# A change to a kernel

A Trainium2 kernel in Tile for eight cores. Each change is traced through the code before it is run; then its result is given, and at the end why.

## The inputs

From the reference program:

~~~python
D_MODEL = 2048
BATCH = 1
SEQ = 1024
DEPTH = 1
GRID_W = 64
CTX_LEN = 256
D_MIX = D_MODEL
DIFF_HEADS = 8
DIFF_HEAD_DIM = 64
DIFF_V_DIM = 2 * DIFF_HEAD_DIM
ATT_W = DIFF_HEADS * DIFF_V_DIM
CONV_W = D_MIX - ATT_W
CONV_K = 31
Q_BLOCK = 128
ROPE_BASE = 10000.0
EPS = 1e-6
Q0 = 0
K0 = Q0 + DIFF_HEADS * 2 * DIFF_HEAD_DIM
V0 = K0 + DIFF_HEADS * 2 * DIFF_HEAD_DIM
GA0 = V0 + ATT_W
U0 = GA0 + ATT_W
GC0 = U0 + 2 * CONV_W
IN_W = GC0 + CONV_W
kernel_name = "hybrid_diffattn_conformer_dit_layer"
_drawn_inputs = setup_float32
def setup_float32(seed: int = 0) -> dict:
    key = jax.random.key(0)
    ks = jax.random.split(key, 24)
    f32 = jnp.float32
    nrm = lambda k, s, sc: (jax.random.normal(k, s, f32) * sc)
    d = DIFF_HEAD_DIM
    return {
        "x": nrm(ks[0], (BATCH, SEQ, D_MODEL), 1.0),
        "c": nrm(ks[1], (BATCH, D_MODEL), 1.0),
        "ctx": nrm(ks[2], (BATCH, CTX_LEN, D_MODEL), 1.0),
        "c_ctx": nrm(ks[3], (D_MODEL,), 1.0),
        "w_ada": nrm(ks[4], (DEPTH, D_MODEL, 3 * D_MODEL), 0.5 * D_MODEL ** -0.5),
        "b_ada": nrm(ks[5], (DEPTH, 3 * D_MODEL), 0.02),
        "norm_g": 1.0 + nrm(ks[6], (DEPTH, D_MODEL), 0.02),
        "w_in": nrm(ks[7], (DEPTH, D_MODEL, IN_W), D_MODEL ** -0.5),
        "q_norm_g": 1.0 + nrm(ks[8], (DEPTH, d), 0.02),
        "k_norm_g": 1.0 + nrm(ks[9], (DEPTH, d), 0.02),
        "lam_q1": nrm(ks[10], (DEPTH, d), 0.1),
        "lam_k1": nrm(ks[11], (DEPTH, d), 0.1),
        "lam_q2": nrm(ks[12], (DEPTH, d), 0.1),
        "lam_k2": nrm(ks[13], (DEPTH, d), 0.1),
        "sub_norm_g": 1.0 + nrm(ks[14], (DEPTH, DIFF_V_DIM), 0.02),
        "conv_w": nrm(ks[15], (DEPTH, CONV_K, CONV_W), CONV_K ** -0.5),
        "conv_b": nrm(ks[16], (DEPTH, CONV_W), 0.02),
        "conv_ln_g": 1.0 + nrm(ks[17], (DEPTH, CONV_W), 0.02),
        "conv_ln_b": nrm(ks[18], (DEPTH, CONV_W), 0.02),
        "w_out": nrm(ks[19], (DEPTH, D_MIX, D_MODEL), D_MIX ** -0.5),
    }
def setup_float32(seed=0):
    import zlib
    import numpy as np
    out = dict(_drawn_inputs(seed))
    spreads = {}
    factors = {'ctx': 3.704,
     'b_ada': 4.06,
     'norm_g': 8.0,
     'q_norm_g': 8.0,
     'k_norm_g': 8.0,
     'lam_q1': 64.0,
     'lam_k1': 5.545,
     'lam_q2': 64.0,
     'lam_k2': 49.32,
     'sub_norm_g': 30.56,
     'conv_b': 24.275,
     'conv_ln_g': 34.859,
     'conv_ln_b': 35.274}
    for name, (base, spread) in spreads.items():
        noise = np.random.default_rng([zlib.crc32(name.encode()), seed]).standard_normal(out[name].shape)
        drawn = base * np.exp(spread * noise) if base else spread * noise
        out[name] = __import__('jax').numpy.asarray(drawn.astype(out[name].dtype))
    for name, factor in factors.items():
        out[name] = (out[name] * factor).astype(out[name].dtype)
    return out
def setup_inputs():
    return {k: jnp.asarray(v).astype(jnp.bfloat16) for k, v in setup_float32(0).items()}
~~~

## The kernel

This version passes the check below.

~~~python
import math
import ml_dtypes
import numpy as np
from concourse import mybir, bass
BF = mybir.dt.bfloat16
F32 = mybir.dt.float32
ACTF = mybir.ActivationFunctionType
ALU = mybir.AluOpType
AX = mybir.AxisListType
GROUPS = [list(range(8))]
EPS = 1e-6
OSC = 2.0 ** -40
OCL = 2.0 ** 58
FMAX = 3.4028234663852886e38
def input_shard_spec():
    ax = ("core_a", "core_b", "hbm")
    return {"ctx": (None, ax, None)}
def _rope_tables():
    pos = np.arange(1024)
    row = (pos // 64).astype(np.float32)
    col = (pos % 64).astype(np.float32)
    inv = (10000.0 ** (-np.arange(16, dtype=np.float32) / 16)).astype(np.float32)
    ar = row[:, None] * inv
    ac = col[:, None] * inv
    ang = np.concatenate([ar, ar, ac, ac], axis=-1)
    cos = np.cos(ang)
    sin = np.sin(ang)
    sgn = np.where((np.arange(64) % 32) < 16, -1.0, 1.0).astype(np.float32)
    f = lambda a: np.ascontiguousarray(a.reshape(8, 128, 64).transpose(1, 0, 2)).astype(ml_dtypes.bfloat16)
    return f(cos), f(sin * sgn)
def kernel(tc, ins, outs):
    nc = tc.nc
    out = outs[0]
    sync = nc.sync
    pe, dve, act, pool = nc.tensor, nc.vector, nc.scalar, nc.gpsimd
    x, ctx, w_in, w_ada = ins["x"], ins["ctx"], ins["w_in"], ins["w_ada"]
    pid = nc.sync.partition_id()
    cosn, sinn = _rope_tables()
    ident_d = nc.inline_tensor(np.eye(128, dtype=np.float32).astype(ml_dtypes.bfloat16), name="c_ident")
    cos_d = nc.inline_tensor(cosn, name="c_cos")
    sin_d = nc.inline_tensor(sinn, name="c_sin")
    i4_d = nc.inline_tensor(np.tile(np.eye(32, dtype=np.float32), (4, 1)).astype(ml_dtypes.bfloat16), name="c_i4")
    from contextlib import ExitStack
    NOSYNC = mybir.DependencyInfo(mybir.DependencyClass.NoSync, mybir.DependencyReason.DATA)
    SYNC = mybir.DependencyInfo(mybir.DependencyClass.Sync, mybir.DependencyReason.DATA)
    with ExitStack() as es:
        sbp = es.enter_context(tc.sbuf_pool(name="sb", bufs=1))
        KB = 1024
        org = dict(base=0, early=94 * KB, late=94 * KB)
        org["pa"] = org["early"] + 33 * KB + 512
        org["pb"] = org["pa"] + 24 * KB
        org["atA"], org["atB"] = org["pa"], org["pb"]
        lim = dict(base=94 * KB, early=33 * KB + 512, late=33 * KB + 512, pa=24 * KB, pb=44 * KB, atA=24 * KB, atB=44 * KB)
        cur = {k: 0 for k in org}
        class Alloc:
            def tile(self, shape, dt, name, reg="base"):
                n = 4 if dt == F32 else 2
                for d in shape[1:]:
                    n *= d
                n = (n + 31) // 32 * 32
                o = org[reg] + cur[reg]
                cur[reg] += n
                assert cur[reg] <= lim[reg], (reg, name, cur[reg])
                return sbp.tile(shape, dt, name=name, offset=o)
        sb = Alloc()
        wk = es.enter_context(tc.sbuf_pool(name="wk", bufs=2))
        X = sb.tile([128, 24576], BF, name="X")
        xall = [X[:, j * 4096:(j + 1) * 4096].rearrange("p (r k t) -> p r k t", r=8, k=4) for j in range(4)]
        call = X[:, 16384:20480].rearrange("p (r k t) -> p r k t", r=8, k=16)
        oall = [X[:, t * 2048:(t + 1) * 2048].rearrange("p (r c) -> p r c", r=8) for t in range(8)]
        cvall = [X[:, 16384 + n * 4096:20480 + n * 4096].rearrange("p (r c) -> p r c", r=8) for n in range(2)]
        adag = [sb.tile([128, 8, 16], F32, name=f"adag{j}") for j in range(4)]
        stg = sb.tile([128, 8, 16], F32, name="stg")
        atall = [sb.tile([128, 8, 128], BF, name=f"atall{t}") for t in range(8)]
        shared = [t[:] for t in (X, *adag, stg, *atall)]
        NS = 5 + 4 + 1 + 2 + 8 + 8
        cc = es.enter_context(tc.collective(replica_groups=GROUPS, shared_outs=shared, sems=NS))
        sems = list(cc.sems)
        st_i = [0]
        def bcast(dst, src, pat="R p f -> S p R f"):
            s = sems[st_i[0]]
            st_i[0] += 1
            inc = cc.remote_dma_broadcast_einops(dst, src, remote_sem=s, repeat=pat)
            cc.wait_inc(s, inc, acquire=[dst])
        es.enter_context(tc.manual_schedule())
        mh = sb.tile([128, 16], F32, name="mh")
        dve.memset(mh[:], -0.5)
        warm = sb.tile([128, 1], F32, name="warm")
        act.activation(warm[:], mh[:, 0:1], ACTF.Tanh)
        xt = sb.tile([128, 2048], BF, name="xt", reg="early")
        ct = sb.tile([32, 2048], BF, name="ct", reg="early")
        wad = [sb.tile([128, 2, 2, 512], BF, name=f"wad{j}", reg="early") for j in range(4)]
        Ec = sb.tile([4, 128], BF, name="Ec")
        Eb = sb.tile([48, 128], BF, name="Eb")
        ident = sb.tile([128, 128], BF, name="ident")
        cosT = sb.tile([128, 8, 64], BF, name="cosT")
        sinT = sb.tile([128, 8, 64], BF, name="sinT")
        qg = sb.tile([128, 2, 64], BF, name="qg")
        sync.dma_start(out=xt[:, 0:1024], in_=x[0, bass.ds(pid * 128, 128), 0:1024])
        sync.dma_start(out=xt[:, 1024:2048], in_=x[0, bass.ds(pid * 128, 128), 1024:2048])
        act.dma_start(out=ident[:], in_=ident_d[:, :])
        act.dma_start(out=ct[:], in_=ctx[0, :, :])
        sync.dma_start(out=Ec[0:2, :], in_=ins["c"][0, bass.ds(pid * 256, 256)].rearrange("(k p) -> k p", p=128))
        sync.dma_start(out=Ec[2:4, :], in_=ins["c_ctx"][bass.ds(pid * 256, 256)].rearrange("(k p) -> k p", p=128))
        wav = w_ada[0, :, :].rearrange("r (h c) -> r h c", h=3)
        def load_wad(j):
            for k in range(2):
                sync.dma_start(out=wad[j][:, k, :, :], in_=wav[bass.ds(pid * 256 + k * 128, 128), 0:2, j * 512:(j + 1) * 512])
        load_wad(0)
        load_wad(1)
        sync.dma_start(out=Eb[0:32, :], in_=ins["b_ada"][0, 0:4096].rearrange("(t p) -> t p", p=128))
        sync.dma_start(out=Eb[32:48, :], in_=ins["norm_g"][0, :].rearrange("(t p) -> t p", p=128))
        sync.dma_start(out=cosT[:], in_=cos_d[:, :, :])
        sync.dma_start(out=sinT[:], in_=sin_d[:, :, :])
        sync.dma_start(out=qg[:, 0, :], in_=ins["q_norm_g"][0, :].partition_broadcast(128))
        sync.dma_start(out=qg[:, 1, :], in_=ins["k_norm_g"][0, :].partition_broadcast(128))
        ones1 = sb.tile([128, 128], BF, name="ones1")
        dve.memset(ones1[:], 1.0)
        def rsq(o, i, n):
            pool.tensor_tensor(o, i, mh[0:o.shape[0], 0:n], ALU.pow)
        pp_ = es.enter_context(tc.psum_pool(name="pp", bufs=1))
        A = [pp_.tile([128, 512], F32, name=f"A{t}", offset=t * 2048) for t in range(8)]
        if True:
            junk = sb.tile([128, 2048], BF, name="junk", reg="early")
            ssx = sb.tile([128, 8], F32, name="ssx")
            h0, h1 = slice(0, 1024), slice(1024, 2048)
            act.activation(junk[:, h0], xt[:, h0], ACTF.Square, accum_out=ssx[:, 0:1])
            dve.scalar_tensor_tensor(junk[:, h1], xt[:, h1], 1.0, xt[:, h1], ALU.mult, ALU.mult, accum_out=ssx[:, 1:2])
            dx = sb.tile([128, 128], BF, name="dx")
            dc = sb.tile([32, 32], BF, name="dc")
            def rstd(j, n_, d_):
                v = ssx[0:n_, 4 + j:5 + j]
                dve.tensor_scalar(v, ssx[0:n_, 2 * j:2 * j + 1], ssx[0:n_, 2 * j + 1:2 * j + 2], None, ALU.add)
                dve.tensor_scalar(v, v, 1.0 / 2048, EPS, ALU.mult, ALU.add)
                rsq(v, v, 1)
                dve.tensor_scalar(d_[:], ident[0:n_, 0:n_], v, None, ALU.mult)
            rstd(0, 128, dx)
            xg = sb.tile([128, 16, 128], BF, name="xg", reg="early")
            cg = sb.tile([128, 16, 32], BF, name="cg", reg="early")
            gates = []
            bc = lambda j: bcast(xall[j].rearrange("p r k t -> p r (k t)"), xg[:, j * 4:j * 4 + 4, :].rearrange("p k t -> p (k t)"))
            def xpose(j):
                for k in range(4):
                    kk = j * 4 + k
                    pe.matmul(A[j][:, k * 128:(k + 1) * 128], lhsT=xt[:, kk * 128:(kk + 1) * 128], rhs=dx[:], start=True, stop=True)
                ev = act.copy if j % 2 else dve.tensor_copy
                gates.append(ev(xg[:, j * 4:j * 4 + 4, :], A[j][:].rearrange("p (k t) -> p k t", k=4)))
            def cpose():
                for kk in range(16):
                    pe.matmul(A[4][:, kk * 32:kk * 32 + 32], lhsT=ct[:, kk * 128:(kk + 1) * 128], rhs=dc[:], start=True, stop=True)
                act.copy(cg[:], A[4][:].rearrange("p (k t) -> p k t", k=16))
            pE = A[5][:, 0:32].bitcast(BF)
            pe.transpose(pE[:, 0:4], Ec[:], ident[0:4, 0:4])
            ep = sb.tile([128, 52], F32, name="ep")
            cf = sb.tile([128, 8], F32, name="cf")
            ch = sb.tile([128, 2, 2], BF, name="ch")
            act.activation(cf[:, 0:4], pE[:, 0:4], ACTF.Tanh, scale=0.5)
            dve.tensor_scalar(cf[:, 4:8], pE[:, 0:4], 0.5, None, ALU.mult)
            dve.scalar_tensor_tensor(ch[:].rearrange("p s k -> p (s k)"), cf[:, 0:4], 1.0, cf[:, 4:8], ALU.add, ALU.mult)
            xpose(0)
            bc(0)
            adas = sb.tile([128, 4, 16], F32, name="adas")
            wvg = sb.tile([128, 16, 4, 128], BF, name="wvg", reg="pa")
            win = w_in[0, :, :].rearrange("(k p) (s c) -> p k s c", p=128, c=1024)
            def load_w(j, gate):
                for sgm in range(4):
                    ld = sync.dma_start(out=wvg[:, j * 4:j * 4 + 4, sgm, :], in_=win[:, j * 4:j * 4 + 4, sgm, bass.ds(pid * 128, 128)])
                    if sgm == 0:
                        tc.add_manual_dep(ld.ins, gate.ins.name, SYNC, reason="weights behind the exchange")
            def ada_part(j):
                pa_ = A[6 if j == 0 else 7][:, j * 64:j * 64 + 16]
                for h in range(2):
                    for i in range(4):
                        for k in range(2):
                            c0 = (h * 4 + i) * 2
                            pe.matmul(pa_[:, c0:c0 + 2], lhsT=wad[j][:, k, h, i * 128:(i + 1) * 128], rhs=ch[:, :, k],
                                      start=(k == 0), stop=(k == 1))
                e = dve.tensor_copy(adas[:, j, :], pa_)
                bcast(adag[j][:], adas[:, j, :])
                return e
            ada = sb.tile([128, 2, 16, 2], F32, name="ada")
            Am = sb.tile([128, 16, 2], F32, name="Am")
            def ada_fin(j):
                js = slice(4 * j, 4 * j + 4)
                dve.tensor_reduce(ada[:, :, js, :].rearrange("p h i s -> p h (i s)"), adag[j][:].rearrange("p r (h i) -> p h i r", h=2), AX.X, ALU.add)
                dve.tensor_tensor(ada[:, :, js, :], ada[:, :, js, :],
                                  ep[:, 0:32].rearrange("p (h k) -> p h k", h=2)[:, :, js].unsqueeze(3).to_broadcast([128, 2, 4, 2]), ALU.add)
                dve.scalar_tensor_tensor(Am[:, js, :], ada[:, 1, js, :], 1.0, ep[:, 32 + 4 * j:36 + 4 * j].unsqueeze(2).to_broadcast([128, 4, 2]), ALU.add, ALU.mult)
            load_w(0, gates[0])
            load_wad(2)
            e0 = ada_part(0)
            xpose(1)
            bc(1)
            load_w(1, e0)
            load_wad(3)
            e1 = ada_part(1)
            xpose(2)
            xpose(3)
            bc(2)
            load_w(2, e1)
            pE2 = A[5][:, 256:320].bitcast(BF)
            pe.transpose(pE2[:, 0:48], Eb[:], ident[0:48, 0:48])
            dve.tensor_copy(ep[:, 0:48], pE2[:, 0:48])
            act.activation(junk[0:32, h0], ct[:, h0], ACTF.Square, accum_out=ssx[0:32, 2:3])
            dve.scalar_tensor_tensor(junk[0:32, h1], ct[:, h1], 1.0, ct[:, h1], ALU.mult, ALU.mult, accum_out=ssx[0:32, 3:4])
            rstd(1, 32, dc)
            cpose()
            for i in range(8):
                pe.matmul(A[5][:], lhsT=ident[:], rhs=xt[:, 0:512], start=True, stop=True)
            dve.tensor_scalar(qg[:, 0, :], qg[:, 0, :], 0.125, None, ALU.mult)
            Cg = sb.tile([128, 8, 4, 64], BF, name="Cg")
            Sg = sb.tile([128, 8, 4, 64], BF, name="Sg")
            for i in range(2):
                g_ = qg[:, i, :]
                for m in range(2):
                    dve.tensor_tensor(Cg[:, :, 2 * i + m, :], cosT[:], g_.unsqueeze(1).to_broadcast([128, 8, 64]), ALU.mult)
                for h in range(2):
                    for gg in range(2):
                        so, sg_ = gg * 32 + h * 16, gg * 32 + (1 - h) * 16
                        dve.tensor_tensor(Sg[:, :, 2 * i, so:so + 16], sinT[:, :, so:so + 16],
                                          g_[:, sg_:sg_ + 16].unsqueeze(1).to_broadcast([128, 8, 16]), ALU.mult)
                dve.tensor_copy(Sg[:, :, 2 * i + 1, :], Sg[:, :, 2 * i, :])
            hT = sb.tile([128, 16, 1024], BF, name="hT", reg="pb")
            hc = sb.tile([128, 16, 256], BF, name="hc", reg="pa")
            kT = sb.tile([128, 1280], BF, name="kT")
            qz = [sb.tile([128, 1024], BF, name=f"qz{m}") for m in range(2)]
            dve.memset(qz[0][64:128, :], 0.0)
            dve.memset(qz[1][0:64, :], 0.0)
            def mods(j):
                ada_fin(j)
                for k in range(4 * j, 4 * j + 4):
                    dve.tensor_scalar(hT[:, k, :].rearrange("p (r t) -> p r t", r=8), xall[j][:, :, k - 4 * j, :],
                                      Am[:, k, 0:1], ada[:, 0, k, 0:1], ALU.mult, ALU.add)
            def mm1(t, k):
                pe.matmul(A[t][:], lhsT=hT[:, k, t * 128:(t + 1) * 128],
                          rhs=wvg[:, k, :, :].rearrange("p a b -> p (a b)"), start=(k == 0), stop=(k == 15))
            mods(0)
            e2 = None
            for k in range(4):
                for t in range(7):
                    mm1(t, k)
                if k == 1:
                    e2 = ada_part(2)
                    bc(3)
                    load_w(3, e2)
            subg = sb.tile([128, 128], BF, name="subg")
            sync.dma_start(out=subg[:], in_=ins["sub_norm_g"][0, :].partition_broadcast(128))
            lamt = sb.tile([128, 4, 64], BF, name="lamt")
            for i, n in enumerate(("lam_q1", "lam_k1", "lam_q2", "lam_k2")):
                sync.dma_start(out=lamt[:, i, :], in_=ins[n][0, :].partition_broadcast(128))
            W = {}
            for sgm, nm_ in ((5, "ug"), (4, "ua"), (6, "gc")):
                W[nm_] = sb.tile([128, 16, 128], BF, name=f"w_{nm_}", reg="pb")
                sync.dma_start(out=W[nm_][:], in_=win[:, :, sgm, bass.ds(pid * 128, 128)])
            ada_part(3)
            bcast(call.rearrange("p r k t -> p r (k t)"), cg[:].rearrange("p k t -> p (k t)"))
            mods(1)
            for k in range(4):
                mm1(7, k)
            for k in range(4, 8):
                for t in range(8):
                    mm1(t, k)
            mods(2)
            for k in range(8, 12):
                for t in range(8):
                    mm1(t, k)
            vt = sb.tile([128, 10, 128], BF, name="vt")
            G = sb.tile([128, 8, 128], BF, name="G", reg="late")
            rq = sb.tile([128, 8, 4], F32, name="rq")
            nrq = sb.tile([128, 8, 2], F32, name="nrq")
            def rstd4(p, n, dst):
                sq = wk.tile([128, 256], BF, name="sq")
                act.activation(sq[:, 0:n * 64], p[:, 0:n * 64], ACTF.Square, scale=0.125)
                dve.tensor_reduce(dst, sq[:, 0:n * 64].rearrange("p (a b) -> p a b", b=64), AX.X, ALU.add)
                pool.tensor_scalar(dst, dst, EPS, None, ALU.add)
                rsq(dst, dst, n)
            t3s = {}
            def postA(t):
                p = A[t]
                sq = wk.tile([128, 256], BF, name="sq")
                act.activation(sq[:], p[:, 0:256], ACTF.Square, scale=0.125)
                th = wk.tile([128, 128], BF, name="th")
                act.activation(th[:], p[:, 384:512], ACTF.Tanh, scale=0.5)
                t1 = wk.tile([128, 256], BF, name="t1")
                t2 = wk.tile([128, 256], BF, name="t2")
                t3 = wk.tile([128, 256], BF, name="t3")
                gt = wk.tile([128, 128], BF, name="gt")
                act.copy(vt[:, 2 + t, :], p[:, 256:384])
                dve.tensor_tensor(t1[:], p[:, 0:256], Cg[:, t, :, :].rearrange("p a b -> p (a b)"), ALU.mult)
                dst = rq[:, t, :]
                dve.tensor_reduce(dst, sq[:].rearrange("p (a b) -> p a b", b=64), AX.X, ALU.add)
                pool.tensor_scalar(dst, dst, EPS, None, ALU.add)
                rsq(dst, dst, 4)
                pv_ = p[:, 0:256].rearrange("p (g h i) -> p g h i", h=2, i=16)
                tv_ = t2[:].rearrange("p (g h i) -> p g h i", h=2, i=16)
                sv_ = Sg[:, t, :, :].rearrange("p a (g h i) -> p (a g) h i", h=2, i=16)
                for h in range(2):
                    dve.tensor_tensor(tv_[:, :, h, :], pv_[:, :, 1 - h, :], sv_[:, :, h, :], ALU.mult)
                dve.scalar_tensor_tensor(gt[:], th[:], 1.0, p[:, 384:512], ALU.add, ALU.mult)
                pool.tensor_tensor(G[:, t, :], gt[:], subg1[:], ALU.mult)
                dve.tensor_tensor(t3[:], t1[:], t2[:], ALU.add)
                for m in range(2):
                    sl = slice(128 + m * 64, 192 + m * 64)
                    dve.tensor_scalar(t3[:, sl], t3[:, sl], rq[:, t, 2 + m:3 + m], None, ALU.mult)
                t3s[t] = t3
            def postB(t):
                t3 = t3s[t]
                pT = A[t][:, 0:128].bitcast(BF)
                pe.transpose(pT[:, 0:128], t3[:, 0:128], ident[:])
                pe.transpose(pT[:, 128:256], t3[:, 128:256], ident[:])
                tsl = slice(t * 128, (t + 1) * 128)
                act.copy(qz[0][0:64, tsl], pT[0:64, 0:128])
                act.copy(qz[1][64:128, tsl], pT[64:128, 0:128])
                dve.tensor_copy(kT[:, 256 + t * 128:384 + t * 128], pT[:, 128:256])
            mods(3)
            for k in range(16):
                act.activation(hc[:, k, :].rearrange("p (r t) -> p r t", r=8), call[:, :, k, :], ACTF.Identity,
                               scale=Am[:, k, 1:2], bias=ada[:, 0, k, 1:2])
            subg1 = sb.tile([128, 128], BF, name="subg1")
            dve.tensor_scalar(subg1[:], subg[:], 0.4, None, ALU.mult)
            for t in range(8):
                for k in range(12, 16):
                    mm1(t, k)
                if t < 2:
                    postA(t)
                if t == 4:
                    postB(0)
                    postA(2)
                if t == 7:
                    postB(1)
                    postA(3)
        cnt = {"f": 0, "a": 0}
        def bank(b, nm_, shape=(128, 512), dt=F32, n=1):
            cnt[nm_] = cnt.get(nm_, 0) + 1
            return pp_.tile(list(shape), dt, name=f"{nm_}{cnt[nm_]}", offset=b * 2048)
        rot = [None]
        def pst(*a):
            if rot[0] is not None:
                b = rot[0]
                rot[0] = (b + 1) % 3
            else:
                b = 0
            return bank(b, "fb")
        def ab(shape=(128, 512), dt=F32):
            b = 1 + cnt["a"] % 2
            cnt["a"] += 1
            return bank(b, "ab", shape, dt)
        kks = {}
        def ctxA(t):
            p = pst()
            for k in range(16):
                pe.matmul(p[:, 0:256], lhsT=hc[:, k, t * 128:(t + 1) * 128],
                          rhs=wvg[:, k, 1:3, :].rearrange("p a b -> p (a b)"), start=(k == 0), stop=(k == 15))
            rk = wk.tile([128, 2], F32, name="rk")
            rstd4(p, 2, rk[:])
            act.copy(vt[:, t, :], p[:, 128:256])
            kk_ = wk.tile([128, 2, 64], BF, name="kk_")
            for m in range(2):
                dve.scalar_tensor_tensor(kk_[:, m, :], p[:, m * 64:(m + 1) * 64], rk[:, m:m + 1], qg[:, 1, :], ALU.mult, ALU.mult)
            kks[t] = kk_
        def ctxB(t):
            pT = bank(t, "cb", (128, 128), BF)
            pe.transpose(pT[:], kks[t][:].rearrange("p a b -> p (a b)"), ident[:])
            act.copy(kT[:, t * 128:(t + 1) * 128], pT[:])
        L = sb.tile([32, 128], BF, name="L")
        i4 = sb.tile([128, 32], BF, name="i4")
        bgt = sb.tile([1, 256], BF, name="bgt")
        for i, n in enumerate(("conv_b", "conv_ln_g", "conv_ln_b")):
            sync.dma_start(out=L[i:i + 1, :], in_=ins[n][0:1, bass.ds(pid * 128, 128)])
        sync.dma_start(out=L[3:19, :], in_=ins["c"][0, :].rearrange("(k p) -> k p", p=128))
        sync.dma_start(out=i4[:], in_=i4_d[:, :])
        sync.dma_start(out=bgt[:], in_=ins["b_ada"][:, bass.ds(pid * 256 + 4096, 256)])
        cwr = sb.tile([31, 128], BF, name="cwr")
        sync.dma_start(out=cwr[:], in_=ins["conv_w"][0, :, bass.ds(pid * 128, 128)])
        wgt = sb.tile([128, 16, 256], BF, name="wgt", reg="late")
        sync.dma_start(out=wgt[:], in_=w_ada[0, :, bass.ds(pid * 256 + 4096, 256)].rearrange("(k p) c -> p k c", p=128))
        def proj(seg, n):
            p = pst()
            for k in range(16):
                pe.matmul(p[:], lhsT=W[seg][:, k, :], rhs=hT[:, k, n * 512:n * 512 + 512], start=(k == 0), stop=(k == 15))
            return p
        yp = sb.tile([128, 1056], BF, name="yp", reg="late")
        dve.memset(yp[:, 0:15], 0.0)
        dve.memset(yp[:, 1039:1056], 0.0)
        Y4 = sb.tile([128, 4, 1052], BF, name="Y4", reg="late")
        cv = sb.tile([128, 1024], BF, name="cv", reg="late")
        cq = sb.tile([128, 1024], BF, name="cq", reg="late")
        gcs = sb.tile([128, 1024], BF, name="gcs", reg="late")
        cvT = sb.tile([128, 1024], BF, name="cvT", reg="late")
        sts = sb.tile([128, 16], F32, name="sts")
        st = sb.tile([128, 16], F32, name="st")
        mr = sb.tile([128, 16], F32, name="mr")
        v8 = sb.tile([128, 8], F32, name="v8")
        mhi = sb.tile([128, 16], BF, name="mhi")
        mlo = sb.tile([128, 16], BF, name="mlo")
        gate = sb.tile([128, 256], BF, name="gate", reg="late")
        sgs = {}
        def ug(n):
            pg = proj("ug", n)
            sgs[n] = wk.tile([128, 512], BF, name="sg")
            act.activation(sgs[n][:], pg[:], ACTF.Tanh, scale=0.5)
        def ua(n):
            pa_ = proj("ua", n)
            sg = sgs[n]
            dve.scalar_tensor_tensor(yp[:, 15 + n * 512:15 + n * 512 + 512], sg[:], 1.0, pa_[:], ALU.add, ALU.mult)
        def shuffle():
            for g in range(4):
                for s_ in range(4):
                    sync.dma_start(out=Y4[s_ * 32:(s_ + 1) * 32, g, :], in_=yp[g * 32:(g + 1) * 32, s_:s_ + 1052])
        def conv(n):
            p = pst()
            for j in range(8):
                for g in range(4):
                    pe.matmul(p[g * 32:(g + 1) * 32, :], lhsT=DW[:, g * 8 + j, :], rhs=Y4[:, g, n * 512 + 4 * j:n * 512 + 4 * j + 512],
                              start=(j == 0), stop=(j == 7), tile_position=(0, g * 32))
            sl = slice(n * 512, n * 512 + 512)
            act.activation(cv[:, sl], p[:], ACTF.Identity, bias=lc[:, 0:1])
            act.activation(cq[:, sl], p[:], ACTF.Square, bias=lc[:, 0:1])
        def stats():
            p = pst()
            for t in range(8):
                pe.matmul(p[:, t:t + 1], lhsT=cv[:, t * 128:(t + 1) * 128], rhs=ones1[:, 0:1], start=True, stop=True)
                pe.matmul(p[:, 8 + t:9 + t], lhsT=cq[:, t * 128:(t + 1) * 128], rhs=ones1[:, 0:1], start=True, stop=True)
            dve.tensor_copy(sts[:], p[:, 0:16])
            bcast(stg[:], sts[:])
        def gconv(n):
            p = proj("gc", n)
            sg = wk.tile([128, 512], BF, name="sg")
            act.activation(sg[:], p[:], ACTF.Tanh, scale=0.5)
            dve.scalar_tensor_tensor(gcs[:, n * 512:n * 512 + 512], sg[:], 1.0, p[:], ALU.add, ALU.mult)
        def lnstat():
            dve.tensor_reduce(st[:], stg[:].rearrange("p r t -> p t r"), AX.X, ALU.add)
            dve.tensor_scalar(st[:], st[:], 1.0 / 1024, None, ALU.mult)
            dve.tensor_tensor(v8[:], st[:, 0:8], st[:, 0:8], ALU.mult)
            dve.tensor_tensor(v8[:], st[:, 8:16], v8[:], ALU.subtract)
            dve.tensor_scalar(v8[:], v8[:], 0.0, EPS, ALU.max, ALU.add)
            rsq(mr[:, 8:16], v8[:], 8)
            dve.tensor_tensor(mr[:, 0:8], st[:, 0:8], mr[:, 8:16], ALU.mult)
            dve.tensor_copy(mhi[:], mr[:])
            dve.tensor_tensor(mlo[:], mr[:], mhi[:], ALU.subtract)
        def lnorm(n):
            sl = slice(n * 512, n * 512 + 512)
            for c0, op in ((8, ALU.mult), (0, ALU.subtract)):
                pp2 = pst()
                for i in range(4):
                    c = c0 + n * 4 + i
                    o = pp2[:, i * 128:(i + 1) * 128]
                    pe.matmul(o, lhsT=mhi[:, c:c + 1].to_broadcast([128, 128]), rhs=ident[:], start=True, stop=False)
                    pe.matmul(o, lhsT=mlo[:, c:c + 1].to_broadcast([128, 128]), rhs=ident[:], start=False, stop=True)
                dve.tensor_tensor(cq[:, sl], (cv if c0 else cq)[:, sl], pp2[:], op)
            th = wk.tile([128, 512], BF, name="sg")
            act.activation(th[:], cq[:, sl], ACTF.Tanh, scale=cvf[:, 0:1], bias=cvf[:, 1:2])
            ln = wk.tile([128, 512], BF, name="ln")
            dve.tensor_scalar(ln[:], cq[:, sl], cvf[:, 2:3], cvf[:, 3:4], ALU.mult, ALU.add)
            dve.scalar_tensor_tensor(ln[:], th[:], 1.0, ln[:], ALU.add, ALU.mult)
            dve.tensor_tensor(cvT[:, sl], ln[:], gcs[:, sl], ALU.mult)
            bcast(cvall[n], cvT[:, sl])
        def gatef():
            ct16 = sb.tile([128, 16], F32, name="ct16")
            act.activation(ct16[:], lc[:, 3:19], ACTF.Tanh, scale=0.5)
            c16h = sb.tile([128, 16], F32, name="c16h")
            dve.tensor_scalar(c16h[:], lc[:, 3:19], 0.5, None, ALU.mult)
            sc16 = sb.tile([128, 16], BF, name="sc16")
            dve.scalar_tensor_tensor(sc16[:], ct16[:], 1.0, c16h[:], ALU.add, ALU.mult)
            pgt = pst()
            for k in range(16):
                pe.matmul(pgt[:, 0:256], lhsT=sc16[:, k:k + 1].to_broadcast([128, 128]), rhs=wgt[:, k, :], start=(k == 0), stop=False)
            pe.matmul(pgt[:, 0:256], lhsT=ones1[0:1, :], rhs=bgt[:], start=False, stop=True)
            act.copy(gate[:], pgt[:, 0:256])
        wout = sb.tile([128, 16, 256], BF, name="wout", reg="atB")
        xres = sb.tile([128, 8, 256], BF, name="xres", reg="atB")
        def late_loads():
            sync.dma_start(out=wout[:], in_=ins["w_out"][0, :, bass.ds(pid * 256, 256)].rearrange("(k p) c -> p k c", p=128))
            sync.dma_start(out=xres[:], in_=x[0, :, bass.ds(pid * 256, 256)].rearrange("(t p) c -> p t c", p=128))
        Pt = [[sb.tile([128, 1280], BF, name=f"P{i}{m}", reg="atA") for m in range(2)] for i in range(2)]
        dgb = [sb.tile([128, 2, 128], BF, name=f"dg{i}", reg="atA") for i in range(2)]
        ocb = [sb.tile([128, 128], F32, name=f"oc{i}", reg="atA") for i in range(2)]
        aTb = [sb.tile([128, 10, 128], BF, name=f"aT{i}", reg="atA") for i in range(2)]
        vidx = m1off = [2, 3, 4, 5, 6, 7, 8, 9, 0, 1]
        S = bank(3, "S", (128, 2560))
        nms, dns, rs_, ats = {}, {}, {}, {}
        def scorex(t, m):
            b = (0, 1536)[m]
            for n in range(2):
                pe.matmul(S[:, b + n * 512:b + n * 512 + 512], lhsT=qz[m][:, t * 128:(t + 1) * 128],
                          rhs=kT[:, 256 + n * 512:768 + n * 512], start=True, stop=True)
        def scorec(t):
            for m in range(2):
                pe.matmul(S[:, 1024 + m * 256:1280 + m * 256], lhsT=qz[m][:, t * 128:(t + 1) * 128], rhs=kT[:, 0:256], start=True, stop=True)
        def smaxx(t, m):
            if m == 0:
                nms[t] = wk.tile([128, 6], F32, name="nm")
                dns[t] = wk.tile([128, 2], F32, name="dn")
            b = (0, 1536)[m]
            dve.tensor_reduce(nms[t][:, m:m + 1], S[:, b:b + 1024], AX.X, ALU.max)
        def smaxc(t):
            dve.tensor_reduce(nms[t][:, 2:4], S[:, 1024:1536].rearrange("p (m k) -> p m k", m=2), AX.X, ALU.max)
        def smaxf(t, m):
            nm = nms[t]
            dve.tensor_scalar(nm[:, 4 + m:5 + m], nm[:, m:m + 1], nm[:, 2 + m:3 + m], nrq[:, t, m:m + 1], ALU.max, ALU.mult)
        def sexp(t, m):
            act.activation(Pt[t % 2][m][:], S[:, m * 1280:(m + 1) * 1280], ACTF.Exp, scale=rq[:, t, m:m + 1],
                           bias=nms[t][:, 4 + m:5 + m], accum_out=dns[t][:, m:m + 1])
        def diags(t):
            r = wk.tile([128, 2], F32, name="r")
            dve.reciprocal(r[:], dns[t][:])
            sc2 = wk.tile([128, 2], F32, name="sc2")
            dve.tensor_tensor(sc2[:], r[:], lamv[:], ALU.mult)
            for m in range(2):
                dve.tensor_scalar(dgb[t % 2][:, m, :], ident[:], sc2[:, m:m + 1], None, ALU.mult)
        def aTg(t, g):
            nb = 4 if g < 2 else 2
            pt = ab()
            P, dg = Pt[t % 2], dgb[t % 2]
            for i in range(nb):
                b = g * 4 + i
                b1 = m1off[b]
                o = pt[:, i * 128:(i + 1) * 128]
                pe.matmul(o, lhsT=P[0][:, b * 128:(b + 1) * 128], rhs=dg[:, 0, :], start=True, stop=False)
                pe.matmul(o, lhsT=P[1][:, b1 * 128:(b1 + 1) * 128], rhs=dg[:, 1, :], start=False, stop=True)
            dst = aTb[t % 2][:, g * 4:g * 4 + nb, :].rearrange("p a b -> p (a b)")
            (dve.tensor_copy if g == 1 else act.copy)(dst, pt[:, 0:nb * 128])
        def pv(t):
            po = ab()
            for b in range(10):
                pe.matmul(po[:, 0:128], lhsT=aTb[t % 2][:, b, :], rhs=vt[:, vidx[b], :], start=(b == 0), stop=(b == 9))
            oc = ocb[t % 2]
            dve.tensor_scalar(oc[:], po[:, 0:128], OCL, -OCL, ALU.min, ALU.max)
            ss = wk.tile([128, 3], F32, name="ss")
            at = wk.tile([128, 128], BF, name="at")
            act.activation(at[:], oc[:], ACTF.Square, accum_out=ss[:, 0:1])
            dve.tensor_scalar(ss[:, 1:2], ss[:, 0:1], 1.0 / 128, EPS * OSC * OSC, ALU.mult, ALU.add)
            dve.tensor_scalar(ss[:, 2:3], ss[:, 0:1], FMAX * OSC * OSC, None, ALU.is_le)
            rsq(ss[:, 1:2], ss[:, 1:2], 1)
            pool.tensor_tensor(ss[:, 1:2], ss[:, 1:2], ss[:, 2:3], ALU.mult)
            ats[t] = (oc, ss, at)
        def atT(t):
            oc, ss, at = ats[t]
            dve.scalar_tensor_tensor(at[:], oc[:], ss[:, 1:2], G[:, t, :], ALU.mult, ALU.mult)
            pT = ab((128, 128), BF)
            pe.transpose(pT[:], at[:], ident[:])
            aTt = wk.tile([128, 128], BF, name="aTt")
            act.copy(aTt[:], pT[:])
            bcast(atall[t][:], aTt[:])
        def outp(t):
            pout = pst()
            n, tt = divmod(t, 4)
            for r_ in range(8):
                pe.matmul(pout[:, 0:256], lhsT=cvall[n][:, r_, tt * 128:(tt + 1) * 128], rhs=wout[:, 8 + r_, :], start=(r_ == 0), stop=False)
            for r_ in range(8):
                pe.matmul(pout[:, 0:256], lhsT=atall[t][:, r_, :], rhs=wout[:, r_, :], start=False, stop=(r_ == 7))
            ob = wk.tile([128, 256], BF, name="ob")
            dve.tensor_tensor(ob[:], pout[:, 0:256], gate[:], ALU.mult)
            dve.tensor_tensor(ob[:], ob[:], xres[:, t, :], ALU.add)
            bcast(oall[t], ob[:])
            sync.dma_start(out=out[0, t * 128:(t + 1) * 128, :], in_=oall[t].rearrange("p r c -> p (r c)"))
        rot[0] = 0
        ctxA(0)
        postB(2)
        postA(4)
        ctxA(1)
        postB(3)
        postA(5)
        ug(0)
        postB(4)
        postA(6)
        ctxB(0)
        ctxB(1)
        postB(5)
        postA(7)
        rot[0] = 0
        ua(0)
        postB(6)
        postB(7)
        dve.tensor_scalar(nrq[:], rq[:, :, 0:2], -1.0, None, ALU.mult)
        rot[0] = None
        le = sb.tile([128, 6], F32, name="le")
        lp = sb.tile([128, 2, 64], F32, name="lp")
        dve.tensor_tensor(lp[:, 0, :], lamt[:, 0, :], lamt[:, 1, :], ALU.mult)
        dve.tensor_tensor(lp[:, 1, :], lamt[:, 2, :], lamt[:, 3, :], ALU.mult)
        dve.tensor_reduce(le[:, 0:2], lp[:], AX.X, ALU.add)
        act.activation(le[:, 2:4], le[:, 0:2], ACTF.Exp)
        nlam = sb.tile([128, 1], F32, name="nlam")
        dve.tensor_tensor(nlam[:], le[:, 3:4], le[:, 2:3], ALU.subtract)
        lamv = sb.tile([128, 2], F32, name="lamv")
        dve.memset(lamv[:, 0:1], OSC)
        dve.tensor_scalar(lamv[:, 1:2], nlam[:], -0.2, OSC, ALU.add, ALU.mult)
        pL = bank(0, "pl", (128, 32), BF)
        pe.transpose(pL[:, 0:19], L[0:19, :], ident[0:19, 0:19])
        lc = sb.tile([128, 19], F32, name="lc")
        dve.tensor_copy(lc[:], pL[:, 0:19])
        cvf = sb.tile([128, 4], F32, name="cvf")
        dve.tensor_scalar(cvf[:, 0:2], lc[:, 1:3], 0.5, None, ALU.mult)
        dve.tensor_scalar(cvf[:, 2:4], lc[:, 1:3], 0.25, None, ALU.mult)
        wch = sb.tile([128, 32], BF, name="wch")
        pW = bank(0, "pw", (128, 32))
        for s_ in range(4):
            for g in range(4):
                pe.matmul(pW[s_ * 32:(s_ + 1) * 32, g * 8:g * 8 + 8], lhsT=cwr[:, g * 32:(g + 1) * 32],
                          rhs=ident[0:31, s_:s_ + 29:4], start=True, stop=True, tile_position=(0, s_ * 32))
        dve.tensor_scalar(wch[:], pW[:], 0.5, None, ALU.mult)
        DW = sb.tile([128, 32, 32], BF, name="DW", reg="late")
        dve.tensor_tensor(DW[:], i4[:].unsqueeze(1).to_broadcast([128, 32, 32]), wch[:].unsqueeze(2).to_broadcast([128, 32, 32]), ALU.mult)
        scorex(0, 0)
        scorec(0)
        scorex(0, 1)
        smaxx(0, 0)
        smaxc(0)
        smaxf(0, 0)
        sexp(0, 0)
        smaxx(0, 1)
        smaxf(0, 1)
        sexp(0, 1)
        nop = lambda: None
        F1 = [lambda: ug(1), lambda: gc_gate(), lambda: (conv(0), conv(1)), lambda: gconv(1), lambda: lnorm(1), nop, lambda: outp(1), lambda: outp(3)]
        F2 = [lambda: (ua(1), shuffle()), lambda: gconv(0), lambda: stats(), lambda: (late_loads(), lnstat(), lnorm(0)), nop, lambda: outp(0), lambda: outp(2), lambda: outp(4)]
        def gc_gate():
            gatef()
        for t in range(8):
            diags(t)
            nx = t + 1 < 8
            if nx:
                scorex(t + 1, 0)
                scorec(t + 1)
                scorex(t + 1, 1)
                smaxx(t + 1, 0)
                smaxc(t + 1)
                smaxf(t + 1, 0)
                sexp(t + 1, 0)
                smaxx(t + 1, 1)
                smaxf(t + 1, 1)
            if t > 0:
                atT(t - 1)
            F1[t]()
            if nx:
                sexp(t + 1, 1)
            aTg(t, 0)
            aTg(t, 1)
            F2[t]()
            aTg(t, 2)
            pv(t)
        outp(5)
        atT(7)
        outp(6)
        outp(7)
~~~

## The check

Each version is built for the chip and then run in the instruction-level simulator with its race detector on. The run must end, and the outputs must be finite and agree with the reference within bounds. A version can fail by a data race, a semaphore race, a deadlock, NaN or inf, wrong values, a read of memory that it has not written, or a refusal by the build. The simulator fills memory that was never written with NaN and refuses most reads of bytes that still belong to an earlier tile. Tile gives a tile its slot at its first write; tiles of one tag take their slots in the order in which the code first writes them, while other ready work may be reordered; a deadlock over slots is found when the kernel is built.

## Change 1, to the kernel above

~~~diff
--- before.py
+++ after.py
@@ -110,10 +110,15 @@
         load_wad(1)
         sync.dma_start(out=Eb[0:32, :], in_=ins["b_ada"][0, 0:4096].rearrange("(t p) -> t p", p=128))
         sync.dma_start(out=Eb[32:48, :], in_=ins["norm_g"][0, :].rearrange("(t p) -> t p", p=128))
-        sync.dma_start(out=cosT[:], in_=cos_d[:, :, :])
-        sync.dma_start(out=sinT[:], in_=sin_d[:, :, :])
-        sync.dma_start(out=qg[:, 0, :], in_=ins["q_norm_g"][0, :].partition_broadcast(128))
-        sync.dma_start(out=qg[:, 1, :], in_=ins["k_norm_g"][0, :].partition_broadcast(128))
+        if True:
+            wvg = sb.tile([128, 16, 4, 128], BF, name="wvg", reg="pa")
+            win = w_in[0, :, :].rearrange("(k p) (s c) -> p k s c", p=128, c=1024)
+            def load_w(j, gate):
+                for sgm in range(4):
+                    ld = sync.dma_start(out=wvg[:, j * 4:j * 4 + 4, sgm, :], in_=win[:, j * 4:j * 4 + 4, sgm, bass.ds(pid * 128, 128)])
+                    if sgm == 0 and gate is not None:
+                        tc.add_manual_dep(ld.ins, gate.ins.name, SYNC, reason="weights behind the exchange")
+            load_w(0, None)
         ones1 = sb.tile([128, 128], BF, name="ones1")
         dve.memset(ones1[:], 1.0)
         def rsq(o, i, n):
@@ -143,8 +148,8 @@
                 for k in range(4):
                     kk = j * 4 + k
                     pe.matmul(A[j][:, k * 128:(k + 1) * 128], lhsT=xt[:, kk * 128:(kk + 1) * 128], rhs=dx[:], start=True, stop=True)
-                ev = act.copy if j % 2 else dve.tensor_copy
-                gates.append(ev(xg[:, j * 4:j * 4 + 4, :], A[j][:].rearrange("p (k t) -> p k t", k=4)))
+                act.copy(xg[:, j * 4:j * 4 + 2, :], A[j][:, 0:256].rearrange("p (k t) -> p k t", k=2))
+                gates.append(dve.tensor_copy(xg[:, j * 4 + 2:j * 4 + 4, :], A[j][:, 256:512].rearrange("p (k t) -> p k t", k=2)))
             def cpose():
                 for kk in range(16):
                     pe.matmul(A[4][:, kk * 32:kk * 32 + 32], lhsT=ct[:, kk * 128:(kk + 1) * 128], rhs=dc[:], start=True, stop=True)
@@ -160,13 +165,6 @@
             xpose(0)
             bc(0)
             adas = sb.tile([128, 4, 16], F32, name="adas")
-            wvg = sb.tile([128, 16, 4, 128], BF, name="wvg", reg="pa")
-            win = w_in[0, :, :].rearrange("(k p) (s c) -> p k s c", p=128, c=1024)
-            def load_w(j, gate):
-                for sgm in range(4):
-                    ld = sync.dma_start(out=wvg[:, j * 4:j * 4 + 4, sgm, :], in_=win[:, j * 4:j * 4 + 4, sgm, bass.ds(pid * 128, 128)])
-                    if sgm == 0:
-                        tc.add_manual_dep(ld.ins, gate.ins.name, SYNC, reason="weights behind the exchange")
             def ada_part(j):
                 pa_ = A[6 if j == 0 else 7][:, j * 64:j * 64 + 16]
                 for h in range(2):
@@ -186,7 +184,10 @@
                 dve.tensor_tensor(ada[:, :, js, :], ada[:, :, js, :],
                                   ep[:, 0:32].rearrange("p (h k) -> p h k", h=2)[:, :, js].unsqueeze(3).to_broadcast([128, 2, 4, 2]), ALU.add)
                 dve.scalar_tensor_tensor(Am[:, js, :], ada[:, 1, js, :], 1.0, ep[:, 32 + 4 * j:36 + 4 * j].unsqueeze(2).to_broadcast([128, 4, 2]), ALU.add, ALU.mult)
-            load_w(0, gates[0])
+            sync.dma_start(out=cosT[:], in_=cos_d[:, :, :])
+            sync.dma_start(out=sinT[:], in_=sin_d[:, :, :])
+            sync.dma_start(out=qg[:, 0, :], in_=ins["q_norm_g"][0, :].partition_broadcast(128))
+            sync.dma_start(out=qg[:, 1, :], in_=ins["k_norm_g"][0, :].partition_broadcast(128))
             load_wad(2)
             e0 = ada_part(0)
             xpose(1)
@@ -275,6 +276,7 @@
                 pool.tensor_scalar(dst, dst, EPS, None, ALU.add)
                 rsq(dst, dst, n)
             t3s = {}
+            t3b = [sb.tile([128, 256], BF, name=f"t3{i}", reg="late") for i in range(3)]
             def postA(t):
                 p = A[t]
                 sq = wk.tile([128, 256], BF, name="sq")
@@ -283,7 +285,7 @@
                 act.activation(th[:], p[:, 384:512], ACTF.Tanh, scale=0.5)
                 t1 = wk.tile([128, 256], BF, name="t1")
                 t2 = wk.tile([128, 256], BF, name="t2")
-                t3 = wk.tile([128, 256], BF, name="t3")
+                t3 = t3b[t % 3]
                 gt = wk.tile([128, 128], BF, name="gt")
                 act.copy(vt[:, 2 + t, :], p[:, 256:384])
                 dve.tensor_tensor(t1[:], p[:, 0:256], Cg[:, t, :, :].rearrange("p a b -> p (a b)"), ALU.mult)
@@ -299,19 +301,19 @@
                 dve.scalar_tensor_tensor(gt[:], th[:], 1.0, p[:, 384:512], ALU.add, ALU.mult)
                 pool.tensor_tensor(G[:, t, :], gt[:], subg1[:], ALU.mult)
                 dve.tensor_tensor(t3[:], t1[:], t2[:], ALU.add)
+                t3s[t] = t3
+            def postB(t):
+                t3 = t3s[t]
                 for m in range(2):
                     sl = slice(128 + m * 64, 192 + m * 64)
                     dve.tensor_scalar(t3[:, sl], t3[:, sl], rq[:, t, 2 + m:3 + m], None, ALU.mult)
-                t3s[t] = t3
-            def postB(t):
-                t3 = t3s[t]
                 pT = A[t][:, 0:128].bitcast(BF)
                 pe.transpose(pT[:, 0:128], t3[:, 0:128], ident[:])
                 pe.transpose(pT[:, 128:256], t3[:, 128:256], ident[:])
                 tsl = slice(t * 128, (t + 1) * 128)
                 act.copy(qz[0][0:64, tsl], pT[0:64, 0:128])
                 act.copy(qz[1][64:128, tsl], pT[64:128, 0:128])
-                dve.tensor_copy(kT[:, 256 + t * 128:384 + t * 128], pT[:, 128:256])
+                act.copy(kT[:, 256 + t * 128:384 + t * 128], pT[:, 128:256])
             mods(3)
             for k in range(16):
                 act.activation(hc[:, k, :].rearrange("p (r t) -> p r t", r=8), call[:, :, k, :], ACTF.Identity,
@@ -323,12 +325,9 @@
                     mm1(t, k)
                 if t < 2:
                     postA(t)
-                if t == 4:
-                    postB(0)
-                    postA(2)
-                if t == 7:
-                    postB(1)
-                    postA(3)
+                if t in (4, 6):
+                    postA(t // 2)
+                    postB(t // 2 - 2)
         cnt = {"f": 0, "a": 0}
         def bank(b, nm_, shape=(128, 512), dt=F32, n=1):
             cnt[nm_] = cnt.get(nm_, 0) + 1
@@ -476,34 +475,35 @@
         dgb = [sb.tile([128, 2, 128], BF, name=f"dg{i}", reg="atA") for i in range(2)]
         ocb = [sb.tile([128, 128], F32, name=f"oc{i}", reg="atA") for i in range(2)]
         aTb = [sb.tile([128, 10, 128], BF, name=f"aT{i}", reg="atA") for i in range(2)]
-        vidx = m1off = [2, 3, 4, 5, 6, 7, 8, 9, 0, 1]
-        S = bank(3, "S", (128, 2560))
+        vidx = [2, 3, 4, 5, 6, 7, 8, 9, 0, 1]
+        m1off = list(range(10))
+        Sx = [bank(3, "Sx", (128, 1024)), bank(5, "Sx", (128, 1024))]
+        Sc = bank(7, "Sc")
         nms, dns, rs_, ats = {}, {}, {}, {}
         def scorex(t, m):
-            b = (0, 1536)[m]
             for n in range(2):
-                pe.matmul(S[:, b + n * 512:b + n * 512 + 512], lhsT=qz[m][:, t * 128:(t + 1) * 128],
+                pe.matmul(Sx[m][:, n * 512:n * 512 + 512], lhsT=qz[m][:, t * 128:(t + 1) * 128],
                           rhs=kT[:, 256 + n * 512:768 + n * 512], start=True, stop=True)
         def scorec(t):
             for m in range(2):
-                pe.matmul(S[:, 1024 + m * 256:1280 + m * 256], lhsT=qz[m][:, t * 128:(t + 1) * 128], rhs=kT[:, 0:256], start=True, stop=True)
+                pe.matmul(Sc[:, m * 256:256 + m * 256], lhsT=qz[m][:, t * 128:(t + 1) * 128], rhs=kT[:, 0:256], start=True, stop=True)
         def smaxx(t, m):
             if m == 0:
-                nms[t] = wk.tile([128, 6], F32, name="nm")
-                dns[t] = wk.tile([128, 2], F32, name="dn")
-            b = (0, 1536)[m]
-            dve.tensor_reduce(nms[t][:, m:m + 1], S[:, b:b + 1024], AX.X, ALU.max)
+                nms[t] = [wk.tile([128, 2], F32, name=f"nm{i}") for i in range(4)]
+                dns[t] = [wk.tile([128, 2], F32, name=f"dn{i}") for i in range(2)]
+            dve.tensor_reduce(nms[t][m][:, 0:1], Sx[m][:], AX.X, ALU.max)
         def smaxc(t):
-            dve.tensor_reduce(nms[t][:, 2:4], S[:, 1024:1536].rearrange("p (m k) -> p m k", m=2), AX.X, ALU.max)
+            dve.tensor_reduce(nms[t][2][:], Sc[:].rearrange("p (m k) -> p m k", m=2), AX.X, ALU.max)
         def smaxf(t, m):
-            nm = nms[t]
-            dve.tensor_scalar(nm[:, 4 + m:5 + m], nm[:, m:m + 1], nm[:, 2 + m:3 + m], nrq[:, t, m:m + 1], ALU.max, ALU.mult)
+            dve.tensor_scalar(nms[t][m][:, 1:2], nms[t][m][:, 0:1], nms[t][2][:, m:m + 1], nrq[:, t, m:m + 1], ALU.max, ALU.mult)
         def sexp(t, m):
-            act.activation(Pt[t % 2][m][:], S[:, m * 1280:(m + 1) * 1280], ACTF.Exp, scale=rq[:, t, m:m + 1],
-                           bias=nms[t][:, 4 + m:5 + m], accum_out=dns[t][:, m:m + 1])
+            for i, (src, sl) in enumerate(((Sx[m][:], slice(0, 1024)), (Sc[:, m * 256:m * 256 + 256], slice(1024, 1280)))):
+                act.activation(Pt[t % 2][m][:, sl], src, ACTF.Exp, scale=rq[:, t, m:m + 1],
+                               bias=nms[t][m][:, 1:2], accum_out=dns[t][i][:, m:m + 1])
         def diags(t):
             r = wk.tile([128, 2], F32, name="r")
-            dve.reciprocal(r[:], dns[t][:])
+            dve.tensor_tensor(r[:], dns[t][0][:], dns[t][1][:], ALU.add)
+            dve.reciprocal(r[:], r[:])
             sc2 = wk.tile([128, 2], F32, name="sc2")
             dve.tensor_tensor(sc2[:], r[:], lamv[:], ALU.mult)
             for m in range(2):
@@ -555,22 +555,22 @@
             bcast(oall[t], ob[:])
             sync.dma_start(out=out[0, t * 128:(t + 1) * 128, :], in_=oall[t].rearrange("p r c -> p (r c)"))
         rot[0] = 0
+        postA(4)
+        postB(2)
         ctxA(0)
-        postB(2)
-        postA(4)
+        postA(5)
+        postB(3)
         ctxA(1)
-        postB(3)
-        postA(5)
+        postA(6)
+        postB(4)
+        ctxB(0)
         ug(0)
-        postB(4)
-        postA(6)
-        ctxB(0)
+        postA(7)
+        postB(5)
         ctxB(1)
-        postB(5)
-        postA(7)
+        postB(6)
         rot[0] = 0
         ua(0)
-        postB(6)
         postB(7)
         dve.tensor_scalar(nrq[:], rq[:, :, 0:2], -1.0, None, ALU.mult)
         rot[0] = None
@@ -611,11 +611,10 @@
         smaxx(0, 1)
         smaxf(0, 1)
         sexp(0, 1)
+        ug(1)
         nop = lambda: None
-        F1 = [lambda: ug(1), lambda: gc_gate(), lambda: (conv(0), conv(1)), lambda: gconv(1), lambda: lnorm(1), nop, lambda: outp(1), lambda: outp(3)]
-        F2 = [lambda: (ua(1), shuffle()), lambda: gconv(0), lambda: stats(), lambda: (late_loads(), lnstat(), lnorm(0)), nop, lambda: outp(0), lambda: outp(2), lambda: outp(4)]
-        def gc_gate():
-            gatef()
+        F1 = [lambda: (ua(1), shuffle()), gatef, lambda: (conv(0), conv(1)), lambda: (lnstat(), lnorm(0)), nop, lambda: outp(1), lambda: outp(3), lambda: outp(5)]
+        F2 = [lambda: gconv(0), lambda: (gconv(1), late_loads()), stats, lambda: lnorm(1), lambda: outp(0), lambda: outp(2), lambda: outp(4), nop]
         for t in range(8):
             diags(t)
             nx = t + 1 < 8
@@ -639,7 +638,6 @@
             F2[t]()
             aTg(t, 2)
             pv(t)
-        outp(5)
+        outp(6)
         atT(7)
-        outp(6)
         outp(7)
~~~

### Trace

1. The hunks in order.
   - Loads: `wvg`, `win` and `load_w` move up. `load_w(0, None)` is ungated, and the loads of `cosT`, `sinT`, `qg` move below `ada_fin`.
   - `xpose`: the evacuation of `A[j]` is split between ACT (columns 0:256) and DVE (256:512).
   - `t3b`: three tiles in region `late` replace wk tag `t3`.
   - `postA`/`postB`: the K scaling moves into `postB`, and the `kT` copy moves to ACT.
   - The last mm1 loop and the tail have a new order of `postA`, `postB`, `ctxA`, `ctxB`, `ug`.
   - Scores: `S` (banks 3-7) becomes `Sx[0]` (3-4), `Sx[1]` (5-6), `Sc` (7). There are new tags `nm0..3`, `dn0..1`, a new `m1off`, and two exps per map.
   - F1/F2: `ug(1)`, `ua(1)`, `shuffle`, `gconv`, `late_loads`, `lnorm` and `outp` change places.

2. Early loads. `wvg` is still the first tile in `pa`: 16384 bytes, then `hc` 8192, total 24576, which equals 24*KB. No earlier tile owns those bytes. `load_w(1, e0)` and `load_w(2, e1)` still pass an instruction; only the first call takes None, and `gate is not None` guards it. Are `qg` and `cosT` written before use? Their DMAs stand before `load_wad(2)`, and the first reader, `dve.tensor_scalar(qg[:, 0, :], ...)`, comes after `cpose()`. `win` exists before the `W` loop. This closes.

3. `xpose(0)`: act.copy writes `xg[:, 0:2, :]` from `A[0][:, 0:256]`, and DVE writes `xg[:, 2:4, :]` from `A[0][:, 256:512]`. The slices are 2*128 = 256 wide and together cover the four blocks that `bc(0)` reads. Can ACT and DVE read bank 0 at once? The Trainium skill (PSUM) says any two engines on one bank and quadrant collide, reads included. Tile's bank tracker serializes same-bank pairs of two engines within a tensor, and both reads are of tensor `A[0]`. `bc` depends on both writers of `xg`. No open edge is left.

4. Space in `late`, in bytes: G 2048, t3b 3*512 = 1536 (3584), wgt 8192 (11776), yp 2112 (13888), Y4 8416 (22304), cv, cq, gcs, cvT 8192 (30496), gate 512 (31008), DW 2048 (33056). The limit is 34304, so the assertion holds. In wk, tag `t3` frees 2*512 and four more 32-byte tags take 2*128, so the pool shrinks.

5. Late tiles shifted by 1536 now cover other early bytes. Early holds xt 0-4096, ct to 8192, wad to 24576, junk to 28672, xg to 32768, cg to 33792. `t3b` lies in 2048-3584, inside `xt`; its first write is in `postA(0)`, after the last `xt` reads in the eight filler matmuls into `A[5]`. DW at 31008-33056 newly touches `cg`, source of the broadcast into `call`. Could that source still be in flight? The broadcast is an instruction tracked as a reader of `cg`, as it is of `xg`, and DW's write follows it in the code, so the tile-overlap dependency covers it. Closed.

6. The `t3b` rotation, slot t % 3. Order: postA 0, 1; at t=4 postA(2), postB(0); at t=6 postA(3), postB(1); then A4 B2, A5 B3, A6 B4, A7 B5, B6, B7. postA(3) overwrites slot 0 after postB(0). postA(4) overwrites slot 1 after postB(1). postA(7) overwrites slot 1 after postB(4). Each reuse follows its last reader, and Tile orders DVE's write behind PE's transposes. The scaling in `postB` reads `rq[:, t, 2 + m]`, produced in `postA(t)`, and precedes both transposes.

7. Banks in the tail. `ctxA(0)` takes bank 0, after postB(0); `ctxA(1)` bank 1, after postB(1); `ug(0)` bank 2, after postB(2). `ctxB(0)` and `ctxB(1)` take banks 0 and 1 after the matching `ctxA`. `ua(0)` takes bank 0 after `ctxB(0)`. Does any later line read `A[0..2]`? postB(3..7) use `A[3..7]` only. `Sx` and `Sc` are first written by `scorex(0, 0)` and later calls, after `postB(7)`.

8. Scores. `Sx` tiles are 1024*4 = 4096 bytes: banks 3-4 and 5-6; `Sc` fills bank 7. Each x matmul writes 512 columns, one bank. `scorec` puts two 256-column single-shot groups in bank 7; the second start clears bits only, and nothing accumulates there. `sexp` now writes x to P columns 0:1024 and context to 1024:1280 for both maps. Does `m1off = list(range(10))` agree? The old map 1 had context first, hence the rotation; now block 8 is context block 0 in both maps, and `vidx[8]` = 0 is `vt[:, 0]`. Consistent.

9. Statistics. `nm0` and `nm1` column 0 are written by `smaxx`, `nm2` by `smaxc`, column 1 by `smaxf`, all before `sexp`. `nm3` is never written or read; a slot comes at first write, so it holds none. `dn0[:, m]` and `dn1[:, m]` are both written for m = 0, 1 before `diags` adds them and takes the reciprocal. Two slots per tag: nms[t+1] is written in iteration t, when nms[t-1] is no longer read. Explicit distinct names give distinct tags.

10. F1/F2 trips. Before the loop: `ug(1)`, bank 0. t=0: `ua(1)`, `shuffle`, `gconv(0)`. t=1: `gatef`, `gconv(1)`, `late_loads`. `wout` and `xres` (12288 bytes) lie over `hT`; the last `hT` reader is `gconv(1)`, earlier in the same lambda. t=2: conv, `stats`. t=3: `lnstat`, `lnorm(0)`, `lnorm(1)`. `sg` has two slots and each use is read before two later ones are made.

11. Outputs. outp(0) at t=4 needs atT(0) (t=1) and cvall[0] (t=3). outp(1), outp(2) at t=5; outp(3), outp(4) at t=6; outp(5) at t=7 after atT(5) at t=6; outp(6) after atT(6) at t=7; outp(7) after atT(7). Broadcasts: 4 + 4 + 1 + 1 + 2 + 8 + 8 = 28 = NS, one semaphore each, in the same order on all cores.

12. Remote overwrite: `cvall[0]` covers `call`. A peer sends it only from `mr`, which needs every core's `stg`; each core sends `sts` after its conv activations, behind its `hc` activations on ACT's FIFO queue. `oall` over `xall` is gated by the same chain. The exchange stays ordered.

13. No fault was found. The riskiest new access is the three-slot `t3b` reuse across `postA(t+3)`, closed by `postB(t)` standing before it in every trip; next is `late_loads` over `hT`, closed by `gconv(1)` before it. A pass is forecast, with small doubt over the unused `nm3` and the moved overlaps.

Verdict before the run: it passes the check (chance of passing: 87 in 100).

### Result

The version passed the check.

## Why change 1 passed

A near version deadlocked:

~~~text
concourse.bass_interp.DeadlockException: Deadlock detected!
Tile t3_585 (needed by I-596, InstTensorTensor from kernel.py::299) is waiting for a slot of tag 't3' (without tag= or offset=, a tile's tag is its name) of pool 'wk' (bufs=2); all of that tag's slots are held by t3_533, t3_555.
If the tiles on a line above must be live at the same time, raise bufs= for their tag or give some of them another tag.
Core 0, ins I-597, InstTensorScalarPtr from kernel.py::305 deadlocked waiting for instruction I-596, InstTensorTensor from kernel.py::299 to start in instruction I-597
[cut]
~~~

From that version to this one (the hunks that bear on the fault; 3 others are left out):

~~~diff
--- before.py
+++ after.py
@@ -274,4 +277,5 @@
                 rsq(dst, dst, n)
             t3s = {}
+            t3b = [sb.tile([128, 256], BF, name=f"t3{i}", reg="late") for i in range(3)]
             def postA(t):
                 p = A[t]
@@ -282,5 +286,5 @@
                 t1 = wk.tile([128, 256], BF, name="t1")
                 t2 = wk.tile([128, 256], BF, name="t2")
-                t3 = wk.tile([128, 256], BF, name="t3")
+                t3 = t3b[t % 3]
                 gt = wk.tile([128, 128], BF, name="gt")
                 act.copy(vt[:, 2 + t, :], p[:, 256:384])
~~~

The change puts `postA(t+2)` ahead of `postB(t)`, so three `t3` tiles are live at once. At t=4 the order is `postA(2)`, then `postB(0)`, while tiles 0 and 1 still wait for their transposes.

The line that keeps this right is `t3 = t3b[t % 3]`, with three tiles at fixed offsets in region `late`. Slot 0 is rewritten in `postA(3)`, after `postB(0)`. Slot 1 is rewritten in `postA(4)`, after `postB(1)`, and so on to `postA(7)`, after `postB(4)`.

The near version still had `t3 = wk.tile([128, 256], BF, name="t3")` in `wk`, whose `bufs=2`. Its message says t3_585, needed by I-596 (a tensor_tensor), waits for a slot held by t3_533 and t3_555: likely the t=2 tile behind tiles 0 and 1. I-597, a tensor-scalar, waits in turn for I-596; likely it is the K scaling of `postB(0)`, which now stands behind that add on the Vector queue. Tile 0 is released only after its second transpose, of columns 128:256, which needs that scaling, so the circle closes. The rule comes from the message: all slots of a tag are held by tiles still to be read, and the reads that would free one stand behind the waiter. The other three hunks are not printed; they are given as not bearing on the fault.

On a chip. No chip run of this version is shown, and a pass in the simulator leaves that open.

The trace in hindsight. The forecast was right. Step 6 decided it: it ran the t % 3 rotation and set each reuse behind its `postB`, though it did not say that two slots would deadlock.
Step 5 bears a recount: "DW at 31008-33056 newly touches `cg`". `cg` spans 32768-33792, and without `t3b` DW ended at 31520, so that part holds. "`t3b` lies in 2048-3584, inside `xt`" also holds, as `xt` spans 0-4096; no false number is left there, so the step stands.
Step 12 rested partly on inference about peers' progress; the pass settles it for the simulator, as it does the unused `nm3`.

To carry over. When a change issues a later producer before an earlier consumer on one in-order engine, count the tiles of each tag live at that point against `bufs`, or against the modulus of a hand rotation.
